# A change to a kernel

A Trainium2 kernel in Tile. Each change is traced through the code before it is run; then its result is given, and at the end why.

## The inputs

From the reference program:

~~~python
D_MODEL = 1024
BATCH = 1
SEQ = 2048
DEPTH = 1
HEAD_DIM = D_MODEL // 16
ATTN_HEADS = 6
ATTN_WIDTH = ATTN_HEADS * HEAD_DIM
ATTN_PATTERNS = ((128, 1), (512, 4), (2048, 16))
HEADS_PER_PATTERN = ATTN_HEADS // len(ATTN_PATTERNS)
CONV_GROUPS = 4
CONV_WIDTH = CONV_GROUPS * HEAD_DIM
CONV_TAPS = 31
LRU_HEADS = 6
LRU_WIDTH = LRU_HEADS * HEAD_DIM
LRU_CONV_TAPS = 4
LRU_C = 8.0
MIX_WIDTH = ATTN_WIDTH + CONV_WIDTH + LRU_WIDTH
D_FF = 4 * D_MODEL
RMS_EPS = 1e-6
LN_EPS = 1e-5
Q0 = 0
K0 = Q0 + ATTN_WIDTH
V0 = K0 + ATTN_WIDTH
CA0 = V0 + ATTN_WIDTH
CG0 = CA0 + CONV_WIDTH
LG0 = CG0 + CONV_WIDTH
LX0 = LG0 + LRU_WIDTH
IN_COLS = LX0 + LRU_WIDTH
kernel_name = "hymba_style_conv_dilattn_rglru_block"
_drawn_inputs = setup_inputs
def setup_inputs(seed: int = 0) -> dict:
    key = jax.random.key(seed)
    ks = jax.random.split(key, 20)
    n = jax.random.normal
    f32 = jnp.float32
    x = n(ks[0], (BATCH, SEQ, D_MODEL), f32)
    norm1_g = 1.0 + 0.02 * n(ks[1], (DEPTH, D_MODEL), f32)
    w_in = n(ks[2], (DEPTH, D_MODEL, IN_COLS), f32) * D_MODEL ** -0.5
    conv_dw_w = n(ks[3], (DEPTH, CONV_TAPS, CONV_WIDTH), f32) * CONV_TAPS ** -0.5
    conv_dw_b = 0.02 * n(ks[4], (DEPTH, CONV_WIDTH), f32)
    conv_ln_g = 1.0 + 0.02 * n(ks[5], (DEPTH, CONV_WIDTH), f32)
    conv_ln_b = 0.02 * n(ks[6], (DEPTH, CONV_WIDTH), f32)
    lru_conv_w = n(ks[7], (DEPTH, LRU_CONV_TAPS, LRU_WIDTH), f32) * LRU_CONV_TAPS ** -0.5
    lru_conv_b = 0.02 * n(ks[8], (DEPTH, LRU_WIDTH), f32)
    blk = LRU_WIDTH // LRU_HEADS
    lru_wa = n(ks[9], (DEPTH, LRU_HEADS, blk, blk), f32) * blk ** -0.5
    lru_ba = 0.02 * n(ks[10], (DEPTH, LRU_WIDTH), f32)
    lru_wx = n(ks[11], (DEPTH, LRU_HEADS, blk, blk), f32) * blk ** -0.5
    lru_bx = 0.02 * n(ks[12], (DEPTH, LRU_WIDTH), f32)
    a_c = jax.random.uniform(ks[13], (DEPTH, LRU_WIDTH), f32, 0.9, 0.999)
    a0 = a_c ** (1.0 / LRU_C)
    lru_lambda = jnp.log(a0) - jnp.log1p(-a0)
    w_out = n(ks[14], (DEPTH, MIX_WIDTH, D_MODEL), f32) * MIX_WIDTH ** -0.5
    norm2_g = 1.0 + 0.02 * n(ks[15], (DEPTH, D_MODEL), f32)
    w_up = n(ks[16], (DEPTH, D_MODEL, D_FF), f32) * D_MODEL ** -0.5
    w_down = n(ks[17], (DEPTH, D_FF, D_MODEL), f32) * D_FF ** -0.5
    final_g = 1.0 + 0.02 * n(ks[18], (D_MODEL,), f32)
    return {"x": x, "norm1_g": norm1_g, "w_in": w_in, "conv_dw_w": conv_dw_w, "conv_dw_b": conv_dw_b,
            "conv_ln_g": conv_ln_g, "conv_ln_b": conv_ln_b, "lru_conv_w": lru_conv_w, "lru_conv_b": lru_conv_b,
            "lru_wa": lru_wa, "lru_ba": lru_ba, "lru_wx": lru_wx, "lru_bx": lru_bx, "lru_lambda": lru_lambda,
            "w_out": w_out, "norm2_g": norm2_g, "w_up": w_up, "w_down": w_down, "final_g": final_g}
def setup_inputs(seed=0):
    import zlib
    import numpy as np
    out = dict(_drawn_inputs(seed))
    spreads = {}
    factors = {'norm1_g': 5.126,
     'conv_dw_b': 31.836,
     'conv_ln_g': 59.464,
     'conv_ln_b': 64.0,
     'lru_ba': 21.866,
     'lru_bx': 43.41,
     'norm2_g': 10.456,
     'final_g': 25.334,
     'lru_conv_b': 5.156}
    for name, (base, spread) in spreads.items():
        noise = np.random.default_rng([zlib.crc32(name.encode()), seed]).standard_normal(out[name].shape)
        drawn = base * np.exp(spread * noise) if base else spread * noise
        out[name] = __import__('jax').numpy.asarray(drawn.astype(out[name].dtype))
    for name, factor in factors.items():
        out[name] = (out[name] * factor).astype(out[name].dtype)
    return out
~~~

## The kernel

This version passes the check below.

~~~python
import numpy as np
import concourse.bass as bass
import concourse.tile as tile
from concourse import mybir
F32 = mybir.dt.float32
F32R = mybir.dt.float32r
AF = mybir.ActivationFunctionType
OP = mybir.AluOpType
PSUM = bass.MemoryType.PSUM
P = 128
D = 1024
S = 2048
HS = 1024
NB = 512
KT = D // P
F = 4096
HD = 64
CH = 4
TCKW = {"schedule_with_timeline_sim": False}
NCHUNK = F // P // CH
RMS_EPS = 1e-6
LN_EPS = 1e-5
TAPS = 31
LTAPS = 4
PATTERNS = ((128, 1), (512, 4), (2048, 16))
MASK = -1.0e30
LOW = -10_000_000
Q_T, K_T, V_T, CA_T, CG_T, LG_T, LX_T = 0, 3, 6, 9, 11, 13, 16
MIX_ORDER = [3, 4, 5, 6, 7, 0, 1, 2]
COLUMN_ORDER = [11, 9, 12, 10, 0, 3, 6, 1, 4, 7, 2, 5, 8, 16, 13, 17, 14, 18, 15]
VEC = {}
_n = 0
for _name, _w in (("norm1_g", KT), ("norm2_g", KT), ("final_g", KT), ("conv_dw_w", 2 * TAPS), ("conv_dw_b", 2),
                  ("conv_ln_g", 2), ("conv_ln_b", 2), ("lru_conv_w", 3 * LTAPS), ("lru_conv_b", 3),
                  ("lru_ba", 3), ("lru_bx", 3), ("lru_lambda", 3)):
    VEC[_name] = (_n, _w)
    _n += _w
VEC_N = _n
CONST_N = 6 * 256 + P
def shape_constants():
    c = np.zeros((P, CONST_N), np.float32)
    slopes = (2.0 ** (-8.0 * np.arange(1, 7) / 6)).astype(np.float32)
    i = np.arange(P)[:, None]
    j = np.arange(P)[None, :]
    for g, (window, dil) in enumerate(PATTERNS):
        if g < 2:
            prev, prev_ok = i + P - j, (i + P - j) <= window // dil
            own, own_ok = i - j, (i - j) >= 0
        else:
            same = (i // 64) == (j // 64)
            prev, prev_ok = 64 + (i % 64) - (j % 64), same
            own, own_ok = (i % 64) - (j % 64), same & ((i % 64) >= (j % 64))
        for h in range(2):
            s = slopes[2 * g + h]
            for n, (dist, ok) in enumerate(((prev, prev_ok), (own, own_ok))):
                bias = -s * (dil * dist).astype(np.float32)
                at = (2 * g + h) * 256 + n * P
                c[:, at:at + P] = np.where(ok, bias, np.float32(MASK))
    c[:, 6 * 256:] = np.eye(P, dtype=np.float32)
    return c
def body(tc, xt, w_in, w_out, w_up, w_down, vecs, lru_wa, lru_wx, consts, out):
    nc = tc.nc
    pools = []
    def pool(name, bufs, space=None):
        kw = {} if space is None else {"space": space}
        cm = tc.tile_pool(name=name, bufs=bufs, **kw)
        p = cm.__enter__()
        pools.append(cm)
        return p
    cst = pool("cst", 1)
    sp_ = pool("slots", 24)
    rp = pool("raw", 5)
    wp = pool("wsplit", 4)
    tp = pool("tmp", 3)
    rrp = pool("rows", 2)
    mp = pool("mix", 11)
    pm = pool("pmain", 4, PSUM)
    px = pool("pattn", 3, PSUM)
    pc = pool("pconv", 1, PSUM)
    head = pool("head", 1)
    def slot():
        return sp_.tile([P, HS], F32R, name="slot", tag="S")
    def acc_tile():
        return accp.tile([P, HS], F32, name="acc", tag="ACC")
    def z_tile():
        return head.tile([P, HS], F32, name="z", tag="Z", bufs=3)
    def wide_tile():
        return head.tile([P, HS + 32], F32, name="wide", tag="W", bufs=5)
    def work(h):
        return wide_tile() if h == 0 else mtile()
    def raw_tile():
        return rp.tile([P, NB], F32, name="raw", tag="RAW")
    def tmp_tile():
        return tp.tile([P, NB], F32, name="tmp", tag="T")
    def row_tile():
        return rrp.tile([P, HS], F32, name="row", tag="RR")
    def mtile():
        return mp.tile([P, 544], F32, name="m", tag="M")
    def main_bank():
        return pm.tile([P, NB], F32, name="mm", tag="mm")
    def mix_bank():
        return px.tile([P, NB], F32, name="mb", tag="mb")
    def conv_bank():
        return pc.tile([P, NB], F32, name="cb", tag="cb")
    def low():
        return tc.high_priority(offset=LOW)
    def first():
        return tc.high_priority()
    zscr = tc.dram_tile([9, P, S], F32, name="zscr")
    uscr = tc.dram_tile([2, P, S + 32], F32, name="uscr")
    lscr = tc.dram_tile([3, P, S + 32], F32, name="lscr")
    gscr = tc.dram_tile([3, P, S], F32, name="gscr")
    oscr = tc.dram_tile([3, P, S], F32, name="oscr")
    rscr = tc.dram_tile([3, 4, S], F32, name="rscr")
    wscr = tc.dram_tile([3, 2, S], F32, name="wscr")
    mscr = tc.dram_tile([8, P, S], F32, name="mscr")
    vec = cst.tile([P, VEC_N], F32, name="vec")
    nc.sync.dma_start(vec, vecs)
    con = cst.tile([P, CONST_N], F32, name="con")
    ident = con[:, 6 * 256:]
    ones_d = cst.tile([P, P], F32, name="ones_d")
    nc.gpsimd.memset(ones_d, 1.0 / D)
    ones_c = cst.tile([P, P], F32, name="ones_c")
    nc.gpsimd.memset(ones_c, 1.0 / 256)
    eps_r = cst.tile([P, 1], F32, name="eps_r")
    nc.gpsimd.memset(eps_r, RMS_EPS)
    eps_l = cst.tile([P, 1], F32, name="eps_l")
    nc.gpsimd.memset(eps_l, LN_EPS)
    wab = cst.tile([P, 6 * P], F32, name="wab")
    splus = cst.tile([P, 16], F32, name="splus")
    stat = [cst.tile([P, 96], F32, name=f"stat{h}") for h in range(2)]
    ncol = [cst.tile([P, 48], F32, name=f"ncol{h}") for h in range(2)]
    def v(name, i=0, n=1):
        at = VEC[name][0] + i
        return vec[:, at:at + n]
    def setup():
        nc.sync.dma_start(con, consts)
        nc.gpsimd.memset(wab, 0.0)
        for m, w in enumerate((lru_wa, lru_wx)):
            for t in range(3):
                for j in range(2):
                    at = (m * 3 + t) * P + j * HD
                    nc.sync.dma_start(wab[j * HD:(j + 1) * HD, at:at + HD], w[2 * t + j])
        zero = cst.tile([P, 32], F32, name="zero")
        nc.gpsimd.memset(zero, 0.0)
        for t in range(2):
            nc.sync.dma_start(uscr[t][:, 0:32], zero)
        for t in range(3):
            nc.sync.dma_start(lscr[t][:, 0:32], zero)
        lam = v("lru_lambda", 0, 3)
        w = [splus[:, 3 * i:3 * i + 3] for i in range(5)]
        nc.scalar.activation(w[0], lam, AF.Abs)
        nc.scalar.activation(w[0], w[0], AF.Exp, scale=-1.0)
        nc.vector.tensor_scalar(w[1], w[0], 2.0, None, op0=OP.add)
        nc.vector.reciprocal(w[1], w[1])
        nc.vector.tensor_tensor(w[0], w[0], w[1], OP.mult)
        nc.vector.tensor_tensor(w[1], w[0], w[0], OP.mult)
        nc.vector.memset(w[2], 1.0 / 19)
        for n in range(17, 0, -2):
            nc.vector.tensor_tensor(w[2], w[2], w[1], OP.mult)
            nc.vector.tensor_scalar(w[2], w[2], 1.0 / n, None, op0=OP.add)
        nc.vector.scalar_tensor_tensor(w[2], w[2], 2.0, w[0], op0=OP.mult, op1=OP.mult)
        nc.vector.tensor_scalar(w[3], lam, -1.0, 0.0, op0=OP.mult, op1=OP.max)
        nc.vector.tensor_add(w[2], w[2], w[3])
        nc.vector.tensor_scalar(w[3], w[2], 8.0, None, op0=OP.mult)
        nc.vector.tensor_scalar(w[4], w[2], -8.0, None, op0=OP.mult)
    def split(raw, h, l, scale=None):
        if scale is None:
            nc.scalar.copy(h, raw)
            nc.vector.tensor_sub(l, raw, h.bitcast(F32))
        else:
            nc.scalar.activation(h, raw, AF.Copy, scale=scale)
            nc.vector.scalar_tensor_tensor(l, raw, scale, h.bitcast(F32), op0=OP.mult, op1=OP.subtract)
    def load_w(src):
        raw = raw_tile()
        nc.sync.dma_start(raw, src)
        h = wp.tile([P, NB], F32R, name="wh", tag="WH")
        l = wp.tile([P, NB], F32R, name="wl", tag="WL")
        split(raw, h, l)
        return h, l
    def products(banks, w, n, a, first_, last_):
        wh, wl = w
        ah, al = a
        sl = slice(n * P, (n + 1) * P)
        for b, bank in enumerate(banks):
            cols = slice(b * NB, (b + 1) * NB)
            nc.tensor.matmul(bank, wh[:, sl], ah[:, cols], start=first_, stop=False)
        for b, bank in enumerate(banks):
            cols = slice(b * NB, (b + 1) * NB)
            nc.tensor.matmul(bank, wh[:, sl], al[:, cols], start=False, stop=False)
        for b, bank in enumerate(banks):
            cols = slice(b * NB, (b + 1) * NB)
            nc.tensor.matmul(bank, wl[:, sl], ah[:, cols], start=False, stop=last_)
    def sum_squares(sq, k, blk, src):
        cols = slice(blk * NB, (blk + 1) * NB)
        if k == 0:
            nc.scalar.activation(sq[:, cols], src, AF.Square)
        else:
            t = tmp_tile()
            nc.scalar.activation(t, src, AF.Square)
            nc.vector.tensor_add(sq[:, cols], sq[:, cols], t)
    def mean_bank(sq, blk, bank):
        nc.tensor.matmul(bank, ones_d, sq[:, blk * NB:(blk + 1) * NB], start=True, stop=True)
        return bank
    def groups(tiles, first_pair, last_pair):
        out_, i = [], 0
        n = len(tiles)
        if first_pair:
            out_.append(tiles[:3])
            i = 3
        stop = n - 2 if last_pair else n
        while i < stop:
            out_.append(tiles[i:i + 1])
            i += 1
        if last_pair:
            out_.append(tiles[stop:])
        return out_
    def project(src, group, acts, nk, evac, hook=None):
        banks = [[main_bank() if i < 2 else mix_bank() for _ in range(2)] for i in range(len(group))]
        w = {}
        for k in range(nk):
            while len(acts) < k + 1:
                acts.more()
            if hook is not None and k == hook[0]:
                hook[1]()
            for i, t in enumerate(group):
                if k % 4 == 0:
                    w[i] = load_w(src(t, k // 4))
                products(banks[i], w[i], k % 4, acts[k], k == 0, k == nk - 1)
            while len(acts) < (min(k + 2, nk) if k < 4 else nk):
                acts.more()
        for i, t in enumerate(group):
            evac(t, banks[i])
    last_x = [None]
    def inproj(h):
        sq = row_tile()
        class Acts(list):
            def more(self):
                k = len(self)
                hh, ll = slot(), slot()
                for blk in range(2):
                    cols = slice(blk * NB, (blk + 1) * NB)
                    raw = raw_tile()
                    dma = nc.sync.dma_start(raw, xt[k][:, h * HS + blk * NB:h * HS + (blk + 1) * NB])
                    if h == 0:
                        last_x[0] = dma
                    split(raw, hh[:, cols], ll[:, cols], v("norm1_g", k))
                    sum_squares(sq, k, blk, raw)
                self.append((hh, ll))
        acts = Acts()
        if h:
            while len(acts) < KT:
                acts.more()
        cols_ = groups(COLUMN_ORDER, h == 0, True)
        r1 = row_tile()
        def norm():
            for blk in range(2):
                cols = slice(blk * NB, (blk + 1) * NB)
                bank = mean_bank(sq, blk, main_bank() if h else (mix_bank, conv_bank)[blk]())
                nc.scalar.activation(r1[:, cols], bank, AF.Sqrt, bias=eps_r)
                nc.vector.reciprocal(r1[:, cols], r1[:, cols])
        gates = {}
        held = []
        tok = slice(h * HS, (h + 1) * HS)
        ptok = slice(32 + h * HS, 32 + (h + 1) * HS)
        def evac(t, banks):
            z = z_tile()
            for b, bank in enumerate(banks):
                cols = slice(b * NB, (b + 1) * NB)
                r = r1[:, cols]
                zc = z[:, cols]
                if t < CA_T:
                    g = t % 3
                    src = bank
                    if g == 1:
                        zc = zc.rearrange("p (r s) -> p s r", r=4)
                        src = bank.rearrange("p (s r) -> p s r", r=4)
                        r = r.rearrange("p (s r) -> p s r", r=4)
                    elif g == 2:
                        zc = z.rearrange("p (r s) -> p s r", r=16)[:, b * 32:(b + 1) * 32, :]
                        src = bank.rearrange("p (s r) -> p s r", r=16)
                        r = r.rearrange("p (s r) -> p s r", r=16)
                    if t < K_T:
                        nc.vector.scalar_tensor_tensor(zc, src, HD ** -0.5, r, op0=OP.mult, op1=OP.mult)
                    else:
                        nc.vector.tensor_mul(zc, src, r)
                else:
                    nc.vector.tensor_mul(zc, bank, r)
                    if CA_T <= t < CG_T:
                        nc.vector.tensor_mul(zc, zc, gates[t - CA_T][:, cols])
            if t < CA_T:
                nc.sync.dma_start(zscr[t][:, tok], z)
            elif t < CG_T:
                nc.sync.dma_start(uscr[t - CA_T][:, ptok], z)
            elif t < LG_T:
                nc.scalar.activation(z, z, AF.Sigmoid)
                gates[t - CG_T] = z
            elif t < LX_T:
                nc.scalar.activation(z, z, AF.Gelu_apprx_tanh)
                nc.sync.dma_start(gscr[t - LG_T][:, tok], z)
            else:
                nc.sync.dma_start(lscr[t - LX_T][:, ptok], z)
        for n, grp in enumerate(cols_):
            src = lambda t, q: w_in[t][:, q * NB:(q + 1) * NB]
            if n == 0 and h == 0:
                project(src, grp, acts, KT, evac, (KT - 2, norm))
            elif n == 0:
                project(src, grp, acts, KT, lambda t, b_: held.append((t, b_)))
                norm()
                for t, b_ in held:
                    evac(t, b_)
            else:
                project(src, grp, acts, KT, evac)
    def conv_mixer(h):
        n = HS if h == 0 else NB
        for t0 in range(h * HS, (h + 1) * HS, n):
            ys = []
            for t in range(2):
                u = work(h)
                nc.sync.dma_start(u[:, :n + 30], uscr[t][:, t0 + 2:t0 + n + 32])
                a = work(h)[:, :n]
                nc.vector.tensor_scalar(a, u[:, 0:n], v("conv_dw_w", t * TAPS), v("conv_dw_b", t), op0=OP.mult, op1=OP.add)
                for k in range(1, TAPS):
                    nc.vector.scalar_tensor_tensor(a, u[:, k:k + n], v("conv_dw_w", t * TAPS + k), a, op0=OP.mult, op1=OP.add)
                ys.append(a)
            for c in range(0, n, NB):
                yc = [a[:, c:c + NB] for a in ys]
                s = work(h)[:, :NB]
                nc.vector.tensor_add(s, yc[0], yc[1])
                bank = conv_bank()
                with first():
                    nc.tensor.matmul(bank, ones_c, s, start=True, stop=True)
                for a in yc:
                    nc.vector.tensor_sub(a, a, bank)
                q0 = work(h)[:, :NB]
                nc.scalar.activation(s, yc[0], AF.Square)
                nc.scalar.activation(q0, yc[1], AF.Square)
                nc.vector.tensor_add(q0, q0, s)
                bank = conv_bank()
                with first():
                    nc.tensor.matmul(bank, ones_c, q0, start=True, stop=True)
                nc.scalar.activation(s, bank, AF.Sqrt, bias=eps_l)
                nc.vector.reciprocal(s, s)
                for t, a in enumerate(yc):
                    nc.vector.tensor_mul(a, a, s)
                    nc.scalar.activation(a, a, AF.Silu, scale=v("conv_ln_g", t), bias=v("conv_ln_b", t))
                    nc.sync.dma_start(mscr[3 + t][:, t0 + c:t0 + c + NB], a)
    state = cst.tile([P, 3], F32, name="state")
    def lru_mixer(h):
        n = HS if h == 0 else NB
        for t0 in range(h * HS, (h + 1) * HS, n):
            for t in range(3):
                x = work(h)
                nc.sync.dma_start(x[:, :n + 3], lscr[t][:, t0 + 29:t0 + n + 32])
                gg = work(h)[:, :n]
                nc.sync.dma_start(gg, gscr[t][:, t0:t0 + n])
                u = work(h)[:, :n]
                nc.vector.tensor_scalar(u, x[:, 0:n], v("lru_conv_w", t * LTAPS), v("lru_conv_b", t), op0=OP.mult, op1=OP.add)
                for k in range(1, LTAPS):
                    nc.vector.scalar_tensor_tensor(u, x[:, k:k + n], v("lru_conv_w", t * LTAPS + k), u, op0=OP.mult, op1=OP.add)
                r, i = work(h)[:, :n], work(h)[:, :n]
                for m, (dst, name) in enumerate(((r, "lru_ba"), (i, "lru_bx"))):
                    for c in range(0, n, NB):
                        bank = conv_bank()
                        with first():
                            nc.tensor.matmul(bank, wab[:, (m * 3 + t) * P:(m * 3 + t + 1) * P], u[:, c:c + NB], start=True, stop=True)
                        nc.scalar.activation(dst[:, c:c + NB], bank, AF.Sigmoid, bias=v(name, t))
                nc.vector.tensor_mul(u, u, i)
                a = work(h)[:, :n]
                nc.scalar.activation(a, r, AF.Exp, scale=splus[:, 12 + t:13 + t])
                nc.scalar.activation(r, r, AF.Tanh, scale=splus[:, 9 + t:10 + t])
                nc.scalar.activation(i, a, AF.Square)
                nc.vector.scalar_tensor_tensor(r, i, 1.0, r, op0=OP.add, op1=OP.mult)
                nc.scalar.activation(r, r, AF.Sqrt)
                nc.vector.tensor_mul(u, u, r)
                init = 0.0 if t0 == 0 else state[:, t:t + 1]
                nc.vector.tensor_tensor_scan(i, a, u, init, OP.mult, OP.add)
                if t0 + n < S:
                    nc.vector.tensor_copy(state[:, t:t + 1], i[:, n - 1:n])
                nc.vector.tensor_mul(gg, gg, i)
                nc.sync.dma_start(mscr[5 + t][:, t0:t0 + n], gg)
    def attn_batch(h, g, bt):
        c0 = h * HS + bt * NB
        q = mtile()[:, :NB]
        nc.sync.dma_start(q, zscr[Q_T + g][:, c0:c0 + NB])
        k = mtile()[:, :NB]
        nc.sync.dma_start(k, zscr[K_T + g][:, c0:c0 + NB])
        vv = mtile()[:, :NB]
        nc.sync.dma_start(vv, zscr[V_T + g][:, c0:c0 + NB])
        back = (P, NB, HS)[g]
        lead = 1 if g == 0 else 4
        has_prev = c0 - back >= 0
        kp = vp = None
        if has_prev:
            kp = mtile()[:, :lead * P]
            nc.sync.dma_start(kp, zscr[K_T + g][:, c0 - back:c0 - back + lead * P])
            vp = mtile()[:, :lead * P]
            nc.sync.dma_start(vp, zscr[V_T + g][:, c0 - back:c0 - back + lead * P])
        def to_tokens(src, n):
            bank = mix_bank()
            with first():
                for u in range(n):
                    nc.tensor.transpose(bank[:, u * P:(u + 1) * P], src[:, u * P:(u + 1) * P], ident)
            dst = mtile()[:, :n * P]
            nc.scalar.copy(dst, bank[:, :n * P])
            return dst
        vt = to_tokens(vv, 4)
        vpt = to_tokens(vp, lead) if has_prev else None
        ob = mix_bank()
        for u in range(4):
            sl = slice(u * P, (u + 1) * P)
            if g == 0:
                prev = (k, vt, slice((u - 1) * P, u * P)) if u else ((kp, vpt, slice(0, P)) if has_prev else None)
            else:
                prev = (kp, vpt, sl) if has_prev else None
            unit = g * 8 + bt * 4 + u
            top = stat[h][:, 4 * unit:4 * unit + 2]
            tot = stat[h][:, 4 * unit + 2:4 * unit + 4]
            neg = ncol[h][:, 2 * unit:2 * unit + 2]
            s = mix_bank()
            sb = mtile()[:, :NB]
            for j in range(2):
                hp = slice(j * HD, (j + 1) * HD)
                lo = 0 if prev else P
                with first():
                    if prev:
                        nc.tensor.matmul(s[:, j * 256:j * 256 + P], q[hp, sl], prev[0][hp, prev[2]], start=True, stop=True)
                    nc.tensor.matmul(s[:, j * 256 + P:j * 256 + 256], q[hp, sl], k[hp, sl], start=True, stop=True)
                at = (2 * g + j) * 256
                nc.vector.tensor_tensor_reduce(
                    sb[:, j * 256 + lo:j * 256 + 256], s[:, j * 256 + lo:j * 256 + 256], con[:, at + lo:at + 256],
                    1.0, -3.0e38, OP.add, OP.max, top[:, j:j + 1])
            nc.vector.tensor_scalar(neg, top, -1.0, None, op0=OP.mult)
            for j in range(2):
                lo = 0 if prev else P
                pj = sb[:, j * 256 + lo:j * 256 + 256]
                nc.scalar.activation(pj, pj, AF.Exp, bias=neg[:, j:j + 1], accum_out=tot[:, j:j + 1])
            pt = mix_bank()
            with first():
                for n in range(4):
                    if n % 2 or prev:
                        nc.tensor.transpose(pt[:, n * P:(n + 1) * P], sb[:, n * P:(n + 1) * P], ident)
            ps = mtile()[:, :NB]
            if prev:
                nc.scalar.copy(ps, pt)
            else:
                for j in range(2):
                    nc.scalar.copy(ps[:, j * 256 + P:j * 256 + 256], pt[:, j * 256 + P:j * 256 + 256])
            for j in range(2):
                hp = slice(j * HD, (j + 1) * HD)
                with first():
                    if prev:
                        pc = slice(prev[2].start + j * HD, prev[2].start + (j + 1) * HD)
                        nc.tensor.matmul(ob[hp, sl], prev[1][:, pc], ps[:, j * 256:j * 256 + P], start=True, stop=False)
                    oc = slice(u * P + j * HD, u * P + (j + 1) * HD)
                    nc.tensor.matmul(ob[hp, sl], vt[:, oc], ps[:, j * 256 + P:j * 256 + 256], start=not prev, stop=True)
        return ob
    def attn_pattern(h, g):
        t0 = h * HS
        if g < 2:
            for bt in range(2):
                ob = attn_batch(h, g, bt)
                o = mtile()[:, :NB]
                if g == 0:
                    nc.scalar.copy(o, ob)
                else:
                    nc.scalar.copy(o.rearrange("p (s r) -> p r s", r=4), ob.rearrange("p (r s) -> p r s", r=4))
                nc.sync.dma_start(oscr[g][:, t0 + bt * NB:t0 + (bt + 1) * NB], o)
        else:
            o = [mtile()[:, :NB] for _ in range(2)]
            for bt in range(2):
                ob = attn_batch(h, g, bt).rearrange("p (r s) -> p r s", r=8)
                for b in range(2):
                    dst = o[b].rearrange("p (s r) -> p r s", r=16)[:, bt * 8:(bt + 1) * 8, :]
                    nc.scalar.copy(dst, ob[:, :, b * 32:(b + 1) * 32])
            for b in range(2):
                nc.sync.dma_start(oscr[g][:, t0 + b * NB:t0 + (b + 1) * NB], o[b])
    def stat_rows(h, g, b):
        bank = mix_bank()
        with first():
            if g < 2:
                for u in range(4):
                    unit = g * 8 + b * 4 + u
                    dst = bank[0:4, u * P:(u + 1) * P] if g == 0 else bank[0:4, u:NB:4]
                    nc.tensor.transpose(dst, stat[h][:, 4 * unit:4 * unit + 4], ident)
            else:
                eye = ident.rearrange("p (j s) -> p j s", j=2)[:, :, b * 32:(b + 1) * 32]
                rows = bank[0:4, :].rearrange("p (s r) -> p r s", r=16)
                for u in range(8):
                    unit = 16 + u
                    nc.tensor.matmul(rows[:, 2 * u:2 * u + 2, :], stat[h][:, 4 * unit:4 * unit + 4], eye, start=True, stop=True)
        row = mtile()
        nc.scalar.copy(row[0:4, :NB], bank[0:4, :])
        nc.sync.dma_start(rscr[g][:, h * HS + b * NB:h * HS + (b + 1) * NB], row[0:4, :NB])
    def combine(h):
        t0 = h * HS
        for g in range(3):
            for b in range(2):
                stat_rows(h, g, b)
        ml = mtile()
        m = ml[:, 0:48].rearrange("p (g w) -> p g w", g=3)
        l = ml[:, 48:96].rearrange("p (g w) -> p g w", g=3)
        top, tot = ml[:, 96:112], ml[:, 112:128]
        for g in range(3):
            for dst, k in ((m, 0), (l, 2)):
                for j in range(2):
                    nc.sync.dma_start(dst[j * HD:(j + 1) * HD, g, :],
                                      rscr[g][k + j, t0:t0 + HS].rearrange("(c w) -> c w", w=16))
        def wide(a):
            return a.unsqueeze(1).to_broadcast([P, 3, 16])
        nc.vector.tensor_max(top, m[:, 0, :], m[:, 1, :])
        nc.vector.tensor_max(top, top, m[:, 2, :])
        nc.vector.tensor_tensor(m, m, wide(top), OP.subtract)
        nc.scalar.activation(m, m, AF.Exp)
        nc.vector.tensor_tensor(l, l, m, OP.mult)
        nc.vector.tensor_add(tot, l[:, 0, :], l[:, 1, :])
        nc.vector.tensor_add(tot, tot, l[:, 2, :])
        nc.vector.reciprocal(tot, tot)
        nc.vector.tensor_tensor(m, m, wide(tot), OP.mult)
        for g in range(3):
            for j in range(2):
                nc.sync.dma_start(wscr[g][j, t0:t0 + HS].rearrange("(c w) -> c w", w=16), m[j * HD:(j + 1) * HD, g, :])
        for b in range(2):
            c = slice(t0 + b * NB, t0 + (b + 1) * NB)
            for g in range(3):
                w = mtile()[:, :NB]
                for j in range(2):
                    nc.sync.dma_start(w[j * HD:(j + 1) * HD, :], wscr[g][j:j + 1, c].to_broadcast([HD, NB]))
                o = mtile()[:, :NB]
                nc.sync.dma_start(o, oscr[g][:, c])
                nc.vector.tensor_mul(o, o, w)
                nc.sync.dma_start(mscr[g][:, c], o)
    def mixers(h):
        with low():
            conv_mixer(h)
            for g in range(3):
                attn_pattern(h, g)
            lru_mixer(h)
            combine(h)
    def outproj(h, hook=None):
        acts = []
        for k in MIX_ORDER:
            hh, ll = slot(), slot()
            for blk in range(2):
                cols = slice(blk * NB, (blk + 1) * NB)
                raw = raw_tile()
                nc.sync.dma_start(raw, mscr[k][:, h * HS + blk * NB:h * HS + (blk + 1) * NB])
                split(raw, hh[:, cols], ll[:, cols])
            acts.append((hh, ll))
        sq = row_tile()
        x1 = [None] * KT
        order = []
        def evac(d, banks):
            x1[d] = acc_tile()
            for b, bank in enumerate(banks):
                cols = slice(b * NB, (b + 1) * NB)
                raw = raw_tile()
                nc.sync.dma_start(raw, xt[d][:, h * HS + b * NB:h * HS + (b + 1) * NB])
                nc.vector.tensor_add(x1[d][:, cols], bank, raw)
                sum_squares(sq, len(order), b, x1[d][:, cols])
            order.append(d)
        xs = [None] * KT
        def split_x1(d):
            hh, ll = slot(), slot()
            for b in range(2):
                cols = slice(b * NB, (b + 1) * NB)
                split(x1[d][:, cols], hh[:, cols], ll[:, cols], v("norm2_g", d))
            xs[d] = (hh, ll)
        for n, grp in enumerate(groups(list(range(KT)), False, True)):
            project(lambda t, q: w_out[t][:, q * NB:(q + 1) * NB], grp, acts, KT, evac, (4, hook) if n == 0 and hook else None)
            if grp[-1] < 4:
                split_x1(grp[-1])
        for d in range(4, KT):
            split_x1(d)
        return x1, xs, sq
    def mlp(h, x1, xs, sq):
        ms = row_tile()
        def rescale():
            for b in range(2):
                cols = slice(b * NB, (b + 1) * NB)
                bank = mean_bank(sq, b, main_bank())
                nc.scalar.activation(ms[:, cols], bank, AF.Identity, bias=eps_r)
            for d in range(KT):
                for b in range(2):
                    cols = slice(b * NB, (b + 1) * NB)
                    nc.vector.tensor_mul(x1[d][:, cols], x1[d][:, cols], ms[:, cols])
            for b in range(2):
                cols = slice(b * NB, (b + 1) * NB)
                nc.vector.reciprocal(ms[:, cols], ms[:, cols])
        def settle():
            for d in range(KT):
                for b in range(2):
                    cols = slice(b * NB, (b + 1) * NB)
                    nc.vector.tensor_mul(x1[d][:, cols], x1[d][:, cols], ms[:, cols])
        def absorb(d, bank, cols, ss):
            nc.vector.tensor_add(x1[d][:, cols], x1[d][:, cols], bank)
            if ss is not None:
                if d == 0:
                    nc.scalar.activation(ss[:, cols], x1[d][:, cols], AF.Square)
                else:
                    t = tmp_tile()[:, :cols.stop - cols.start]
                    nc.scalar.activation(t, x1[d][:, cols], AF.Square)
                    nc.vector.tensor_add(ss[:, cols], ss[:, cols], t)
        def finish(ss, cols):
            bank = main_bank()[:, :cols.stop - cols.start]
            nc.tensor.matmul(bank, ones_d, ss[:, cols], start=True, stop=True)
            nc.scalar.activation(ss[:, cols], bank, AF.Sqrt, bias=eps_r)
            nc.vector.reciprocal(ss[:, cols], ss[:, cols])
            for d in range(KT):
                nc.vector.scalar_tensor_tensor(x1[d][:, cols], x1[d][:, cols], v("final_g", d), ss[:, cols], op0=OP.mult, op1=OP.mult)
                nc.sync.dma_start(out[d][:, h * HS + cols.start:h * HS + cols.stop], x1[d][:, cols])
        for c in range(NCHUNK):
            ffs = []
            last = c == NCHUNK - 1
            ss = row_tile() if last else None
            def evac_up(t, banks):
                hh, ll = slot(), slot()
                for b, bank in enumerate(banks):
                    cols = slice(b * NB, (b + 1) * NB)
                    r = tmp_tile()
                    nc.scalar.activation(r, bank, AF.Relu)
                    nc.vector.tensor_mul(r, r, r)
                    if last:
                        nc.vector.tensor_mul(r, r, ms[:, cols])
                    split(r, hh[:, cols], ll[:, cols])
                ffs.append((hh, ll))
            for i in range(CH):
                project(lambda t, q: w_up[t][:, q * NB:(q + 1) * NB], [c * CH + i], xs, KT, evac_up)
                if c == 0 and i == 1:
                    rescale()
                if last and i == 0:
                    settle()
            def evac_down(d, banks):
                for b, bank in enumerate(banks):
                    absorb(d, bank, slice(b * NB, (b + 1) * NB), ss)
            if last and h == 1:
                wd = []
                for d in range(KT):
                    if d < 5:
                        pair = [mp.tile([P, NB], F32R, name="wd", tag="M") for _ in range(2)]
                    elif d % 2:
                        big = [slot(), slot()]
                        pair = [t[:, :NB] for t in big]
                    else:
                        pair = [t[:, NB:] for t in big]
                    raw = raw_tile()
                    nc.sync.dma_start(raw, w_down[c][d])
                    split(raw, *pair)
                    wd.append(pair)
                todo = None
                for cols in (slice(0, 512), slice(512, 768), slice(768, 1024)):
                    for d in range(KT):
                        bank = main_bank()[:, :cols.stop - cols.start]
                        for k in range(CH):
                            sl = slice(k * P, (k + 1) * P)
                            nc.tensor.matmul(bank, wd[d][0][:, sl], ffs[k][0][:, cols], start=k == 0, stop=False)
                            nc.tensor.matmul(bank, wd[d][0][:, sl], ffs[k][1][:, cols], start=False, stop=False)
                            nc.tensor.matmul(bank, wd[d][1][:, sl], ffs[k][0][:, cols], start=False, stop=k == CH - 1)
                        absorb(d, bank, cols, ss)
                        if d == 2 and todo is not None:
                            finish(ss, todo)
                    todo = cols
                finish(ss, todo)
            else:
                for d in range(KT):
                    project(lambda t, q: w_down[c][t], [d], ffs, CH, evac_down)
        def close():
            for b in range(2):
                finish(ss, slice(b * NB, (b + 1) * NB))
        return close
    inproj(0)
    with tc.issue_after(last_x[0].ins):
        setup()
    mixers(0)
    inproj(1)
    pools.pop().__exit__(None, None, None)
    accp = pool("acc", 8)
    mixers(1)
    close = mlp(0, *outproj(0))
    mlp(1, *outproj(1, close))
    for cm in reversed(pools):
        cm.__exit__(None, None, None)
_LAUNCH = (("xt", (KT, P, S)), ("w_in", (19, P, KT * P)), ("w_out", (KT, P, KT * P)), ("w_up", (F // P, P, KT * P)),
           ("w_down", (NCHUNK, KT, P, CH * P)), ("vecs", (P, VEC_N)), ("lru_wa", (6, HD, HD)), ("lru_wx", (6, HD, HD)),
           ("consts", (P, CONST_N)))
def kernel(**inputs):
    import concourse.bacc as bacc
    from concourse.bass_utils import run_bass_kernel_spmd
    a = {k: np.asarray(x) for k, x in inputs.items()}
    def lhs(w, m):
        return w.reshape(KT, P, m, P).transpose(2, 1, 0, 3).reshape(m, P, KT * P)
    def chan(x):
        return x.reshape(-1, x.shape[-1] // P, P).transpose(2, 1, 0).reshape(P, -1)
    arrays = {
        "xt": a["x"][0].T.reshape(KT, P, S),
        "w_in": lhs(a["w_in"][0], 19),
        "w_out": lhs(a["w_out"][0].reshape(KT, P, D)[MIX_ORDER].reshape(D, D), KT),
        "w_up": lhs(a["w_up"][0], F // P),
        "w_down": a["w_down"][0].reshape(NCHUNK, CH, P, KT, P).transpose(0, 3, 2, 1, 4).reshape(NCHUNK, KT, P, CH * P),
        "vecs": np.concatenate([chan(a[n] if n == "final_g" else a[n][0]) for n in VEC], axis=1),
        "lru_wa": a["lru_wa"][0],
        "lru_wx": a["lru_wx"][0],
        "consts": shape_constants(),
    }
    arrays = {f"in_{k}": np.ascontiguousarray(x) for k, x in arrays.items()}
    nc = bacc.Bacc("TRN2", target_bir_lowering=False, num_devices=1)
    args = [nc.dram_tensor(f"in_{n}", shape, F32, kind="ExternalInput").ap() for n, shape in _LAUNCH]
    out = nc.dram_tensor("out", (KT, P, S), F32, kind="ExternalOutput").ap()
    with tile.TileContext(nc, **TCKW) as tc:
        body(tc, *args, out)
    r = run_bass_kernel_spmd(nc, [arrays], core_ids=[0])
    got = r.results[0]["out"]
    return np.ascontiguousarray(got.reshape(D, S).T).reshape(1, S, D)
~~~

## The check

Each version is built for the chip and then run in the instruction-level simulator with its race detector on. The run must end, and the outputs must be finite and agree with the reference within bounds. A version can fail by a data race, a semaphore race, a deadlock, NaN or inf, wrong values, a read of memory that it has not written, or a refusal by the build. The simulator fills memory that was never written with NaN and refuses most reads of bytes that still belong to an earlier tile. Tile gives a tile its slot at its first write; tiles of one tag take their slots in the order in which the code first writes them, while other ready work may be reordered; a deadlock over slots is found when the kernel is built. The race detector takes semaphore waits and drains, with what follows from them, as order. Queue order serves between TensorE's matmuls and transposes, except in the row-tile case below; on another engine it does not order a compute instruction's write after an earlier compute instruction's read, whatever the distance. It also counts as data races, when nothing orders them, two engines on one PSUM bank and 32-partition quadrant, reads included; two matmuls from different row tiles of one tiling mode into one bank and quadrant; and two Pool instructions in which different Q7 cores both read or both write the same 16 partitions, the cores being counted from each operand's start partition. A wait on an engine's compute instruction covers its earlier compute instructions. Most reads of SBUF or PSUM bytes last written under another tensor's name are refused, padding included.

## Change 1, to the kernel above

~~~diff
--- before.py
+++ after.py
@@ -96,6 +96,11 @@
         return rrp.tile([P, HS], F32, name="row", tag="RR")
     def mtile():
         return mp.tile([P, 544], F32, name="m", tag="M")
+    def work_pair(h):
+        if h == 0:
+            t = head.tile([P, HS + 32], F32R, name="wr", tag="W", bufs=5)
+            return t[:, :NB], t[:, NB:HS]
+        return tuple(mp.tile([P, 544], F32R, name="mr", tag="M")[:, :NB] for _ in range(2))
     def main_bank():
         return pm.tile([P, NB], F32, name="mm", tag="mm")
     def mix_bank():
@@ -120,13 +125,14 @@
     ident = con[:, 6 * 256:]
     ones_d = cst.tile([P, P], F32, name="ones_d")
     nc.gpsimd.memset(ones_d, 1.0 / D)
-    ones_c = cst.tile([P, P], F32, name="ones_c")
-    nc.gpsimd.memset(ones_c, 1.0 / 256)
+    ones_cr = cst.tile([P, P], F32R, name="ones_cr")
+    nc.scalar.activation(ones_cr, ones_d, AF.Copy, scale=D / 256.0)
     eps_r = cst.tile([P, 1], F32, name="eps_r")
     nc.gpsimd.memset(eps_r, RMS_EPS)
     eps_l = cst.tile([P, 1], F32, name="eps_l")
     nc.gpsimd.memset(eps_l, LN_EPS)
-    wab = cst.tile([P, 6 * P], F32, name="wab")
+    gate_h = cst.tile([P, 6 * P], F32R, name="gate_h")
+    gate_l = cst.tile([P, 6 * P], F32R, name="gate_l")
     splus = cst.tile([P, 16], F32, name="splus")
     stat = [cst.tile([P, 96], F32, name=f"stat{h}") for h in range(2)]
     ncol = [cst.tile([P, 48], F32, name=f"ncol{h}") for h in range(2)]
@@ -135,12 +141,13 @@
         return vec[:, at:at + n]
     def setup():
         nc.sync.dma_start(con, consts)
-        nc.gpsimd.memset(wab, 0.0)
         for m, w in enumerate((lru_wa, lru_wx)):
+            raw = raw_tile()[:, :3 * P]
+            nc.gpsimd.memset(raw, 0.0)
             for t in range(3):
                 for j in range(2):
-                    at = (m * 3 + t) * P + j * HD
-                    nc.sync.dma_start(wab[j * HD:(j + 1) * HD, at:at + HD], w[2 * t + j])
+                    nc.sync.dma_start(raw[j * HD:(j + 1) * HD, t * P + j * HD:t * P + (j + 1) * HD], w[2 * t + j])
+            split(raw, gate_h[:, m * 3 * P:(m + 1) * 3 * P], gate_l[:, m * 3 * P:(m + 1) * 3 * P])
         zero = cst.tile([P, 32], F32, name="zero")
         nc.gpsimd.memset(zero, 0.0)
         for t in range(2):
@@ -199,6 +206,12 @@
             t = tmp_tile()
             nc.scalar.activation(t, src, AF.Square)
             nc.vector.tensor_add(sq[:, cols], sq[:, cols], t)
+    def total(bank, ones, src, pair):
+        h, l = pair
+        split(src, h, l)
+        with first():
+            nc.tensor.matmul(bank, ones, h, start=True, stop=False)
+            nc.tensor.matmul(bank, ones, l, start=False, stop=True)
     def mean_bank(sq, blk, bank):
         nc.tensor.matmul(bank, ones_d, sq[:, blk * NB:(blk + 1) * NB], start=True, stop=True)
         return bank
@@ -328,8 +341,7 @@
                 s = work(h)[:, :NB]
                 nc.vector.tensor_add(s, yc[0], yc[1])
                 bank = conv_bank()
-                with first():
-                    nc.tensor.matmul(bank, ones_c, s, start=True, stop=True)
+                total(bank, ones_cr, s, work_pair(h))
                 for a in yc:
                     nc.vector.tensor_sub(a, a, bank)
                 q0 = work(h)[:, :NB]
@@ -337,8 +349,7 @@
                 nc.scalar.activation(q0, yc[1], AF.Square)
                 nc.vector.tensor_add(q0, q0, s)
                 bank = conv_bank()
-                with first():
-                    nc.tensor.matmul(bank, ones_c, q0, start=True, stop=True)
+                total(bank, ones_cr, q0, work_pair(h))
                 nc.scalar.activation(s, bank, AF.Sqrt, bias=eps_l)
                 nc.vector.reciprocal(s, s)
                 for t, a in enumerate(yc):
@@ -352,20 +363,25 @@
             for t in range(3):
                 x = work(h)
                 nc.sync.dma_start(x[:, :n + 3], lscr[t][:, t0 + 29:t0 + n + 32])
-                gg = work(h)[:, :n]
-                nc.sync.dma_start(gg, gscr[t][:, t0:t0 + n])
                 u = work(h)[:, :n]
                 nc.vector.tensor_scalar(u, x[:, 0:n], v("lru_conv_w", t * LTAPS), v("lru_conv_b", t), op0=OP.mult, op1=OP.add)
                 for k in range(1, LTAPS):
                     nc.vector.scalar_tensor_tensor(u, x[:, k:k + n], v("lru_conv_w", t * LTAPS + k), u, op0=OP.mult, op1=OP.add)
                 r, i = work(h)[:, :n], work(h)[:, :n]
-                for m, (dst, name) in enumerate(((r, "lru_ba"), (i, "lru_bx"))):
-                    for c in range(0, n, NB):
+                for c in range(0, n, NB):
+                    uh, ul = work_pair(h)
+                    split(u[:, c:c + NB], uh, ul)
+                    for m, (dst, name) in enumerate(((r, "lru_ba"), (i, "lru_bx"))):
                         bank = conv_bank()
+                        wc = slice((m * 3 + t) * P, (m * 3 + t + 1) * P)
                         with first():
-                            nc.tensor.matmul(bank, wab[:, (m * 3 + t) * P:(m * 3 + t + 1) * P], u[:, c:c + NB], start=True, stop=True)
+                            nc.tensor.matmul(bank, gate_h[:, wc], uh, start=True, stop=False)
+                            nc.tensor.matmul(bank, gate_h[:, wc], ul, start=False, stop=False)
+                            nc.tensor.matmul(bank, gate_l[:, wc], uh, start=False, stop=True)
                         nc.scalar.activation(dst[:, c:c + NB], bank, AF.Sigmoid, bias=v(name, t))
                 nc.vector.tensor_mul(u, u, i)
+                gg = work(h)[:, :n]
+                nc.sync.dma_start(gg, gscr[t][:, t0:t0 + n])
                 a = work(h)[:, :n]
                 nc.scalar.activation(a, r, AF.Exp, scale=splus[:, 12 + t:13 + t])
                 nc.scalar.activation(r, r, AF.Tanh, scale=splus[:, 9 + t:10 + t])
~~~

### Trace

1. Hunks in order.
 - `work_pair(h)`: a new F32R tile `wr` [P, 1056] under tag W for h = 0, or two `mr` tiles [P, 544] under tag M for h = 1.
 - `ones_c` F32 becomes `ones_cr` F32R, filled by ScalarE from `ones_d`; `wab` becomes `gate_h` and `gate_l`, each [P, 768] F32R.
 - `setup()`: two RAW tiles, a memset and six DMAs each, then `split` into the gate tiles.
 - `total(...)`: a split, then two matmuls into one pconv bank.
 - `conv_mixer`: both ones matmuls become `total`.
 - `lru_mixer`: the loops swap to c outside m, three matmuls per bank, and `gg` moves below the gate product.

2. Space. `gate_h` plus `gate_l` is 6144 bytes against 3072 for `wab`, and `ones_cr` matches `ones_c`, so cst grows by 3072.
 - cst afterwards, with small tiles rounded to 32 bytes: vec 116 columns, 480; con 1664 columns, 6656; ones 1024; eps 64; gates 6144; splus 64; stat 768; ncol 384; zero 128; state 32. The sum is 15744.
 - Other pools: slots 24·4096 = 98304; raw 10240; wsplit with two tags of 4, 16384; tmp 6144; rows 8192; mix 11·2176 = 23936; head 3·4096 + 5·4224 = 33408. The sum is 196608.
 - The total is 212352. The Trainium skill gives 224 KiB active per partition less a 16 KiB descriptor scratch, about 208 KiB, so about 500 bytes remain.
 - If small tiles were rounded to 128 bytes, the additions are vec 32, eps 192, splus 64, ncol 128 and state 96, 512 in all: 212864. `acc` at 32768 later replaces head at 33408. It fits, narrowly; any reserve by the builder beyond the scratch is not in the printed lines.

3. `ones_cr`. `nc.scalar.activation(ones_cr, ones_d, AF.Copy, scale=D / 256.0)` gives 4/1024 = 1/256, a power of two, so rounding costs nothing. Its source is written by `nc.gpsimd.memset(ones_d, 1.0 / D)` just above, a dependency through a tile that Tile tracks. No `ones_c` or `wab` name remains in any changed or context line: both conv uses and the lru use are replaced.

4. `setup()`, m = 0: does `split` read anything unwritten? `raw = raw_tile()[:, :3 * P]` covers 384 columns, and `nc.gpsimd.memset(raw, 0.0)` writes all of them on 128 partitions. DMAs for t = 0, j = 0 write rows 0:64, columns 0:64; t = 1, j = 1 write rows 64:128, columns 192:256; t = 2, j = 1 reach columns 320:384. Each overlaps the memset, a write after write on one tile which Tile orders. `split` then fills `gate_h[:, 0:384]`; for m = 1, columns 384:768. The reader uses `slice((m * 3 + t) * P, ...)`: m = 1, t = 2 gives 640:768. Every column is written before use, in the same block-diagonal layout as `wab`.

5. RAW order. The setup raws are first written by Pool after all RAW tiles of `inproj(0)`, since `setup()` is traced after it. Could `inproj(0)` need setup? Its evacuation uses `r1`, `gates` and scratch DRAM; the zero DMAs touch columns 0:32 while evacuation writes from 32 on. The setup raws are freed by `split` alone, which needs only their DMAs, and `issue_after(last_x[0].ins)` points at an earlier DMA. `inproj(1)` raws queue behind two tiles that drain by themselves. No cycle.

6. W slots (5) in conv, h = 0, n = 1024. First writes run u0, a0, u1, a1, s, wr, q0, wr', then s for c = 1.
 - u0 dies after the tap loop, as does u1. At `wr`: a0, a1, s, wr are held. `wr` is freed by the two matmuls of `total`, which need only the pconv bank.
 - At `wr'`: a0, a1, s, q0, wr' make exactly five, and the first `wr` has been freed without needing q0.
 - For c = 1, the new s needs a slot: `wr'` is freed by its matmuls and q0 likewise by its split. The old s lives until `tensor_mul(a, a, s)`, which asks for no slot. The sequence closes.
 - The single pconv bank: the first is released by the two `tensor_sub` reads, before the second `total` needs it.

7. W slots in lru, h = 0. First writes run x, u, wr0, r, i, wr1, gg, a: r and i are written by the sigmoids, after wr0's split.
 - At wr0: x (dead after its taps), u, wr0. At r and i for c = 0: u, wr0, r, i. At wr1: u, r, i, wr1, with wr0 possibly still held: five.
 - At gg: u, r, i, gg, with wr1 freed after the third matmul of m = 1; those matmuls wait on the bank, which the earlier sigmoid releases into an r or i already placed. At a: u, r, i, gg, a = five.
 - The next x needs one; `tensor_tensor_scan(i, a, u, ...)` is the last use of u and a, and asks for none. Middle trip t = 1 and last t = 2 repeat this. Had gg kept its old place, wr1 would have met u, r, i, gg, wr0 and waited only for wr0; the move avoids a tight spot for `a` as well.

8. M slots (11) for h = 1. Conv peaks at a0, a1, s, q0 and two `mr` tiles, six plus leftovers that die. Lru peaks at u, r, i and one pair, then u, r, i, gg, a. Attention tiles come between in code order: each batch frees its own by later instructions that need PSUM from pattn and further M slots. Conv's tiles precede them and need nothing of attention. No blocking holder appears.

9. Operand legality. Both operands of every new matmul are F32R: `ones_cr` with h, l; `gate_h`, `gate_l` with uh, ul. Each is written as F32R by ScalarE copy or VectorE subtract. Moving width is 512 columns, one bank. `h.bitcast(F32)` acts on a slice, as `split(raw, hh[:, cols], ...)` does in form. `wr` shares tag W with an F32 tile of the same byte size; columns 1024:1056 are never read. For `mr`, columns 512:544 are not read either.

10. PSUM flags and order. In `total`, start on h, add on l; in lru, start, add, stop. All three are TensorE writes into one bank over full rows, which run in program order by the Trainium skill, and only one group is open in that bank since pconv has one slot. The reader waits on the tile's last writer through Tile.

11. Values. h + l reproduces the F32 source to far below rounding of one product; ones is exact, so the means hold. The gate drops only low times low. Swapping c and m changes no operand: `dst[:, c:c + NB]` receives bank (m, c) as before. `gg` holds `gscr` columns t0:t0+n and is first used by `tensor_mul(gg, gg, i)`, after its new load. `split(u...)` reads u before `tensor_mul(u, u, i)` rewrites it, a tracked write after read.

12. Weighing. No step reaches a failure. The riskiest new access is the `wr` tile among five W slots with gg and a; it closes because the six matmuls on wr1 release it without another W slot, and those on wr0 need only the slot for r. The residual doubt is the roughly 500 bytes of space left in step 2. The forecast is that this version passes.

Verdict before the run: it passes the check (chance of passing: 86 in 100).

### Result

The version passed the check.

## Why change 1 passed

A near version deadlocked:

~~~text
DeadlockException: Deadlock detected!
Tile wr_1661 (needed by I-1663, InstTensorTensor from kernel.py::176) is waiting for a slot of tag 'W' of pool 'head' (bufs=5); all of that tag's slots are held by wide_1578, wide_1612, wide_1644, wide_1655, wr_1660.
If the tiles on a line above must be live at the same time, raise bufs= for their tag or give some of them another tag.
  line 722, in kernel: with tile.TileContext(nc, **TCKW) as tc:
~~~

From that version to this one (the hunks that bear on the fault; 4 others are left out):

~~~diff
--- before.py
+++ after.py
@@ -97,6 +97,9 @@
     def mtile():
         return mp.tile([P, 544], F32, name="m", tag="M")
-    def work_r(h):
-        return (head.tile([P, HS + 32], F32R, name="wr", tag="W", bufs=5) if h == 0 else mp.tile([P, 544], F32R, name="mr", tag="M"))[:, :NB]
+    def work_pair(h):
+        if h == 0:
+            t = head.tile([P, HS + 32], F32R, name="wr", tag="W", bufs=5)
+            return t[:, :NB], t[:, NB:HS]
+        return tuple(mp.tile([P, 544], F32R, name="mr", tag="M")[:, :NB] for _ in range(2))
     def main_bank():
         return pm.tile([P, NB], F32, name="mm", tag="mm")
@@ -206,13 +207,12 @@
             nc.scalar.activation(t, src, AF.Square)
             nc.vector.tensor_add(sq[:, cols], sq[:, cols], t)
-    def total(bank, ones, src, new):
-        h, l = new(), new()
+    def total(bank, ones, src, pair):
+        h, l = pair
         split(src, h, l)
-        nc.tensor.matmul(bank, ones, h, start=True, stop=False)
-        nc.tensor.matmul(bank, ones, l, start=False, stop=True)
-    def tmp_r(n=NB):
-        return tp.tile([P, NB], F32R, name="tr", tag="T")[:, :n]
+        with first():
+            nc.tensor.matmul(bank, ones, h, start=True, stop=False)
+            nc.tensor.matmul(bank, ones, l, start=False, stop=True)
     def mean_bank(sq, blk, bank):
-        total(bank, ones_dr, sq[:, blk * NB:(blk + 1) * NB], tmp_r)
+        nc.tensor.matmul(bank, ones_d, sq[:, blk * NB:(blk + 1) * NB], start=True, stop=True)
         return bank
     def groups(tiles, first_pair, last_pair):
@@ -342,6 +342,5 @@
                 nc.vector.tensor_add(s, yc[0], yc[1])
                 bank = conv_bank()
-                with first():
-                    total(bank, ones_cr, s, lambda: work_r(h))
+                total(bank, ones_cr, s, work_pair(h))
                 for a in yc:
                     nc.vector.tensor_sub(a, a, bank)
@@ -351,6 +350,5 @@
                 nc.vector.tensor_add(q0, q0, s)
                 bank = conv_bank()
-                with first():
-                    total(bank, ones_cr, q0, lambda: work_r(h))
+                total(bank, ones_cr, q0, work_pair(h))
                 nc.scalar.activation(s, bank, AF.Sqrt, bias=eps_l)
                 nc.vector.reciprocal(s, s)
~~~

The place closest to breaking is tag W of `head`, with `bufs=5`, in `conv_mixer(0)` at the second `total`. There both `a` tiles are still needed by the normalisation, `s` by the later `nc.scalar.activation(s, bank, AF.Sqrt, bias=eps_l)`, and `q0` is the source being split. That is four slots, so one remains for both split halves.

`work_pair` keeps to one: its single tile `wr` gives `return t[:, :NB], t[:, NB:HS]`. The peak is five. The split and the two matmuls ask for no other W slot, so `wr` and `q0` are released, and the `s` of the next trip can be placed.

The near version ran `h, l = new(), new()` with `work_r(h)`, one W tile per half. Its message lists five holders: `wide_1578`, `wide_1612`, `wide_1644`, `wide_1655`, `wr_1660`. These are likely the two `a`, `s`, `q0` and the high half. `wr_1661`, the low half, is needed by `I-1663`, an `InstTensorTensor`, likely the `tensor_sub` in `split`. That instruction must run before `q0` or the high half can be freed, so the sixth slot never comes. The first `total` needed only five even there: two `a`, `s` and two halves.

The deciding rule is that all of a tag's live tiles must fit its `bufs`; the message states it.

On a chip. No chip run of this version is shown, and a pass in the simulator leaves that open.

The trace in hindsight. The forecast was right. Step 6 decided it: `a0, a1, s, q0, wr' make exactly five`, against `bufs=5`, matches the near version's sixth tile.

One aside in step 7 is false: "the move avoids a tight spot for `a` as well". At `a` the live tiles are `u`, `r`, `i`, `gg` and `a`, five with `gg` in its old place or its new one.

Step 2's sums recount to 212352 and 212864 bytes against about 208 KiB. The passing build settles its open doubt about the roughly 500 bytes. The builder's padding stayed a guess there, as the printed lines do not give it.

To carry over. When a change splits an operand into high and low halves under an existing tag, count the slots live at the tightest call, including the source and tiles needed afterwards, and check whether the halves share one tile.
